# A change to a kernel

A Trainium2 kernel in raw Bass. Each change is traced through the code before it is run; then its result is given, and at the end why.

## The inputs

From the reference program:

~~~python
D_MODEL = 1024
BATCH = 1
SEQ = 2048
DEPTH = 1
DEC_BATCH = 8
DEC_SEQ = 8
PAST_LEN = 8192
PAGE_SIZE = 128
PLE_DIM = 256
NORM_EPS = 1e-6
GLA_HEADS = 4
GLA_DK = D_MODEL // 2 // GLA_HEADS
GLA_DV = D_MODEL // GLA_HEADS
GLA_KEY = GLA_HEADS * GLA_DK
GLA_VAL = GLA_HEADS * GLA_DV
GLA_LOWRANK = 16
GLA_TAU = 16.0
GLA_CHUNK = 64
DIL_GROUPS = ((128, 1), (512, 4), (2048, 16))
DIL_HEADS = 4
DIL_HD = 128
DIL_WIDTH = DIL_HEADS * DIL_HD
DIL_QKV = len(DIL_GROUPS) * DIL_WIDTH
IN_SPLITS = (GLA_KEY, GLA_KEY, GLA_VAL, GLA_VAL, GLA_LOWRANK,
             DIL_QKV, DIL_QKV, DIL_QKV, DIL_WIDTH, D_MODEL, D_MODEL)
IN_WIDTH = sum(IN_SPLITS)
kernel_name = "gla_dilated_window_gated_hybrid_step"
_drawn_inputs = setup_inputs
def setup_inputs(seed: int = 0) -> dict:
    key = jax.random.key(seed)
    ks = jax.random.split(key, 24)
    f32 = jnp.float32
    nrm = lambda k, shape, sc: jax.random.normal(k, shape, f32) * sc
    buf_len = [min(w, PAST_LEN) for (w, _) in DIL_GROUPS]
    return {
        "x_prompt": nrm(ks[0], (BATCH, SEQ, D_MODEL), 1.0),
        "x_sample": nrm(ks[1], (DEC_BATCH, DEC_SEQ, D_MODEL), 1.0),
        "state_gla": nrm(ks[2], (DEPTH, DEC_BATCH, GLA_HEADS, GLA_DK, GLA_DV), 1.0),
        "cache_kv_w128": nrm(ks[3], (DEPTH, DEC_BATCH, buf_len[0], 2, DIL_HEADS, DIL_HD), 1.0),
        "cache_kv_w512": nrm(ks[4], (DEPTH, DEC_BATCH, buf_len[1], 2, DIL_HEADS, DIL_HD), 1.0),
        "cache_kv_w2048": nrm(ks[5], (DEPTH, DEC_BATCH, buf_len[2], 2, DIL_HEADS, DIL_HD), 1.0),
        "p_prompt": nrm(ks[6], (DEPTH, BATCH, SEQ, PLE_DIM), 1.0),
        "p_sample": nrm(ks[7], (DEPTH, DEC_BATCH, DEC_SEQ, PLE_DIM), 1.0),
        "g_pre": 1.0 + nrm(ks[8], (DEPTH, D_MODEL), 0.02),
        "g_post": 1.0 + nrm(ks[9], (DEPTH, D_MODEL), 0.02),
        "w_in": nrm(ks[10], (DEPTH, D_MODEL, IN_WIDTH), D_MODEL ** -0.5),
        "w_gla_lr": nrm(ks[11], (DEPTH, GLA_LOWRANK, GLA_KEY), GLA_LOWRANK ** -0.5),
        "b_gla_lr": nrm(ks[12], (DEPTH, GLA_KEY), 0.02),
        "g_gla_norm": 1.0 + nrm(ks[13], (DEPTH, GLA_VAL), 0.02),
        "w_gla_branch": nrm(ks[14], (DEPTH, GLA_VAL, D_MODEL), GLA_VAL ** -0.5),
        "w_dil_branch": nrm(ks[15], (DEPTH, DIL_WIDTH, D_MODEL), DIL_WIDTH ** -0.5),
        "w_out": nrm(ks[16], (DEPTH, D_MODEL, D_MODEL), D_MODEL ** -0.5),
        "w_ple_proj": nrm(ks[17], (DEPTH, PLE_DIM, D_MODEL), PLE_DIM ** -0.5),
        "w_ple_gate": nrm(ks[18], (DEPTH, D_MODEL, D_MODEL), D_MODEL ** -0.5),
    }
def setup_inputs(seed=0):
    import zlib
    import numpy as np
    out = dict(_drawn_inputs(seed))
    spreads = {}
    factors = {'g_post': 4.255, 'b_gla_lr': 6.569, 'g_gla_norm': 4.157}
    for name, (base, spread) in spreads.items():
        noise = np.random.default_rng([zlib.crc32(name.encode()), seed]).standard_normal(out[name].shape)
        drawn = base * np.exp(spread * noise) if base else spread * noise
        out[name] = __import__('jax').numpy.asarray(drawn.astype(out[name].dtype))
    for name, factor in factors.items():
        out[name] = (out[name] * factor).astype(out[name].dtype)
    return out
~~~

## The kernel

This version passes the check below. Parts that the changes do not touch are left out, as marked.

~~~python
from contextlib import ExitStack
import math
import numpy as np
import concourse.bass as bass
from concourse import mybir
F32 = mybir.dt.float32
F16 = mybir.dt.float16
ALU = mybir.AluOpType
ACT = mybir.ActivationFunctionType
AX_X = mybir.AxisListType.X
P = 128
BANK = 512
D_MODEL = 1024
SEQ = 2048
DEC_BATCH = 8
DEC_SEQ = 8
SAMPLES = DEC_BATCH * DEC_SEQ
TOKENS = SEQ + SAMPLES
TOKEN_TILES = -(-TOKENS // P)
K_TILES = D_MODEL // P
NORM_EPS = 1e-6
HEADS = 4
GLA_DK = 128
# ... lines 24 to 49 left out
U_WIDTH = U_GB + D_MODEL
COLUMN_TILES = U_WIDTH // BANK
PIECE = 2
PIECES = K_TILES // PIECE
W_SCALE = 64.0
START = 1
def apart(eng):
    eng.nop(nofuse=True)
class Core:
# ... lines 59 to 64 left out
    def bind(self, ctx, prefix=""):
# ... lines 66 to 68 left out
        def sb(name, shape, dt=F32):
            return ctx.enter_context(nc.sbuf_tensor(prefix + name, shape, dt))
# ... lines 71 to 75 left out
        def banks(name):
            return [ctx.enter_context(nc.psum_tensor(f"{prefix}{name}{b}", [P, BANK], F32)) for b in range(8)]
# ... lines 78 to 80 left out
    before = np.where(j >= i, 0.0, MASKED)
# ... lines 82 to 88 left out
    for at in range(0, P, QUAD):
# ... lines 90 to 122 left out
SLOTS = 2
# ... lines 124 to 142 left out
def wait(eng, sem, n):
    if n > 0:
        eng.wait_ge(sem, n)
class Inputs:
# ... lines 147 to 151 left out
        self.x_prompt, self.x_sample, self.g_pre, self.identity, self.xn_hi, self.xn_lo, self.bank = \
# ... lines 153 to 174 left out
        self.lo_ready = one("lo_ready")
# ... lines 176 to 206 left out
        rows = self.rows(t)
# ... lines 208 to 212 left out
        rows = self.rows(t)
# ... lines 214 to 218 left out
    def scale(self, dve, t):
# ... lines 220 to 222 left out
        dve.scalar_tensor_tensor(out=self.tile(t), in0=self.tile(t), scalar=self.rstd[:self.rows(t), t:t + 1], in1=self.g[:self.rows(t), :],
                                 op0=ALU.mult, op1=ALU.mult).then_inc(self.scaled, 1)
    def place(self, t, c):
        n, rows = t * SLOTS + c, self.rows(t)
        ks = slice(c * K_TILES // SLOTS, (c + 1) * K_TILES // SLOTS)
        return n, self.bank[n % len(self.bank)][:, :].rearrange("p (k t) -> p k t", t=P)[:, :, :rows], ks, slice(t * P, t * P + rows)
    def turn(self, pe, t):
        rows = self.rows(t)
        pe.wait_ge(self.scaled, t + 1)
        for c in range(SLOTS):
            n, bank, ks, _ = self.place(t, c)
            wait(pe, self.lo_ready, n + 1 - len(self.bank))
# ... lines 235 to 237 left out
    def keep_hi(self, act, t, c):
        n, bank, ks, tokens = self.place(t, c)
        act.wait_ge(self.turned, n + 1)
        act.activation(self.xn_hi[:, ks, tokens], bank, ACT.Copy).then_inc(self.hi_ready, 1)
    def keep_lo(self, dve, t, c):
        n, bank, ks, tokens = self.place(t, c)
        dve.wait_ge(self.hi_ready, n + 1)
        dve.tensor_tensor(self.xn_lo[:, ks, tokens], bank, self.xn_hi[:, ks, tokens], ALU.subtract).then_inc(self.lo_ready, 1)
    def wait_read(self, sp, t):
        if t < self.FIRST:
            sp.wait_ge(self.turned, (t + 1) * SLOTS)
        else:
            sp.wait_ge(self.row_lo, t - self.FIRST + 1)
    def wait_turned(self, eng, t):
        n = t - self.FIRST
        eng.wait_ge(self.row_turned[n % 2], 32 * (n // 2 + 1))
    def wait_all(self, eng):
        eng.wait_ge(self.lo_ready, self.UNITS)
        for t in range(TOKEN_TILES - 2, TOKEN_TILES):
            self.wait_turned(eng, t)
    def split_hi(self, act, t):
        n, rows = t - self.FIRST, self.rows(t)
# ... lines 260 to 262 left out
        act.activation(self.row[n % 2][0][:rows, :], self.tile(t), ACT.Copy).then_inc(self.row_hi, 1)
    def split_lo(self, dve, t):
        n, rows = t - self.FIRST, self.rows(t)
# ... lines 266 to 268 left out
        n, rows = t - self.FIRST, self.rows(t)
        sp.wait_ge(self.row_lo, n + 1)
        for part, xn in enumerate((self.xn_hi, self.xn_lo)):
            sp.dma_start_transpose(xn[:, :, t * P:t * P + rows], self.row[n % 2][part][:rows, :]).then_inc(self.row_turned[n % 2], 16)
    def scalar(self, act, slot):
        t, half = divmod(slot, SLOTS)
# ... lines 275 to 285 left out
        t, half = divmod(slot, SLOTS)
# ... lines 287 to 297 left out
        t, half = divmod(slot, SLOTS)
# ... lines 299 to 301 left out
        t, half = divmod(slot, SLOTS)
# ... lines 303 to 306 left out
    def wait_half(self, pe, t, half):
        if t < self.FIRST:
            pe.wait_ge(self.lo_ready, t * SLOTS + half + 1)
        elif half == 0:
            self.wait_turned(pe, t)
class Stores:
    def __init__(self, sem):
        self.stored = [[sem(f"stored{e}{s}", start=0) for s in range(2)] for e in range(2)]
    def wait_projected(self, eng, tiles):
        for e in range(2):
            for s in range(2):
                wait(eng, self.stored[e][s], self.landed(e, s, tiles))
    def landed(self, e, s, tiles):
        return 16 * sum(2 if m % TOKEN_TILES == TOKEN_TILES - 1 else 1 for m in range(tiles) if m % 2 == e and m // 2 % 2 == s)
    def wait_tiles(self, eng, tiles):
        for e in range(2):
            for s in range(2):
                wait(eng, self.stored[e][s], self.landed(e, s, tiles * TOKEN_TILES))
class Gla:
# ... lines 326 to 360 left out
        self.S = [bank[2], bank[1]]
# ... lines 362 to 411 left out
    def done(self, eng):
        n = self.steps
        wait(eng, self.state_ready, n)
        for s in range(2):
            wait(eng, self.o_stored[s], n // 2 * 16)
        if self.carried:
            wait(eng, self.state_stored[0], 16)
        else:
            for s in range(2):
                wait(eng, self.state_stored[s], n // 2 * 16)
# ... lines 422 to 442 left out
        c, at = divmod(r - 2 + p, p)
        if at == 0 and 1 <= c < self.steps:
            self.load(q, c)
        c, at = divmod(r - p - 1, p)
# ... lines 447 to 504 left out
    def scalar(self, act, r):
        decays, prepare, attend, finish = self.parts(r)
        T, flat = self.T, self.flat
        if attend is not None:
# ... lines 509 to 511 left out
            act.activation(flat(self.k_endT[s]), self.KE[:T, :], ACT.Copy).then_inc(self.k_end_kept, 1)
        if decays is not None:
# ... lines 514 to 520 left out
            act.activation(flat(self.z), flat(self.z), ACT.Exp, scale=-1.0 / W_SCALE).then_inc(self.z_exp_ready, 1)
            act.wait_ge(self.z_exp_ready, c + 1)
            act.activation(flat(self.z), flat(self.z), ACT.Ln, bias=1.0).then_inc(self.z_log_ready, 1)
        if finish is not None:
# ... lines 525 to 528 left out
            act.activation(self.o[s][:, BANK:2 * BANK], self.O[1][:T, :], ACT.Copy).then_inc(self.o_kept, 1)
        if prepare is not None:
# ... lines 531 to 533 left out
            act.activation(flat(self.grow), flat(self.decay), ACT.Exp, scale=1.0 / GLA_TAU).then_inc(self.grow_ready, 1)
            act.wait_ge(self.to_end_ready, c + 1)
            act.activation(flat(self.end_decay), flat(self.to_end), ACT.Exp, scale=1.0 / GLA_TAU).then_inc(self.end_ready, 1)
            act.wait_ge(self.grow_ready, c + 1)
            act.activation(flat(self.shrink), flat(self.decay), ACT.Exp, scale=-1.0 / GLA_TAU).then_inc(self.shrink_ready, 1)
# ... lines 539 to 545 left out
    def vector(self, dve, r):
# ... lines 547 to 571 left out
        if decays is not None:
            c = decays
            dve.wait_ge(self.z_log_ready, c + 1)
            dve.scalar_tensor_tensor(out=flat(self.log_a), in0=flat(self.log_a), scalar=-1.0, in1=flat(self.z),
                                     op0=ALU.mult, op1=ALU.subtract).then_inc(self.log_a_ready, 1)
        if prepare is not None:
# ... lines 578 to 580 left out
            dve.tensor_tensor_scan(flat(decay), self.starts_sb[:, :], flat(self.log_a), 0.0,
                                   ALU.mult, ALU.add).then_inc(self.decay_ready, 1)
# ... lines 583 to 590 left out
            scale = GLA_DK ** -0.5
            if halves == 2:
                dve.scalar_tensor_tensor(out=self.q_late[:, :, :], in0=self.query(s, 1), scalar=scale, in1=grow[:, :, 1, :],
                                         op0=ALU.mult, op1=ALU.mult).then_inc(self.crossing_ready, 1)
# ... lines 595 to 599 left out
            if halves == 2:
                dve.tensor_tensor(self.k_early[:, :, :], self.key(s, 0), end_decay[:, :, 0, :], ALU.mult).then_inc(self.crossing_ready, 1)
# ... lines 602 to 608 left out
            dve.tensor_tensor(flat(self.k_inv), self.qk[s][:, HEADS:, :].rearrange("p h c -> p (h c)"), flat(self.shrink), ALU.mult).then_inc(self.scaled, 1)
class SampleGla:
# ... lines 611 to 614 left out
    def __init__(self, bind, bank, U, state_in, state_out, L, w_lr, b_lr, causal, starts, identity, OA):
# ... lines 616 to 618 left out
        tokens = [P, HEADS, DEC_BATCH, DEC_SEQ]
# ... lines 620 to 640 left out
        self.S = [bank[q][:, :GLA_DV] for q in range(4)]
# ... lines 642 to 671 left out
        i, at = divmod(r - self.FIRST, 2)
# ... lines 673 to 682 left out
    def done(self, eng):
        wait(eng, self.state_ready, self.STEPS)
        wait(eng, self.o_stored, DEC_BATCH * 16)
        wait(eng, self.state_stored, DEC_BATCH * 16)
# ... lines 687 to 759 left out
    def scalar(self, act, r):
        flat = self.flat
        if r == 0:
            act.wait_ge(self.z_made, 1)
            act.activation(flat(self.z), self.Z[:, :HEADS * SAMPLES], ACT.Abs).then_inc(self.z_abs_ready, 1)
            act.wait_ge(self.z_abs_ready, 1)
            act.activation(flat(self.z), flat(self.z), ACT.Exp, scale=-1.0).then_inc(self.z_exp_ready, 1)
            act.wait_ge(self.z_exp_ready, 1)
            act.activation(flat(self.z), flat(self.z), ACT.Ln, bias=1.0).then_inc(self.z_log_ready, 1)
        if r == 1:
            act.wait_ge(self.decay_ready, 1)
            act.activation(flat(self.grow), flat(self.decay), ACT.Exp, scale=1.0 / GLA_TAU).then_inc(self.grow_ready, 1)
            act.wait_ge(self.to_end_ready, 1)
            act.activation(flat(self.to_end), flat(self.to_end), ACT.Exp, scale=1.0 / GLA_TAU).then_inc(self.end_ready, 1)
            act.wait_ge(self.grow_ready, 1)
            act.activation(flat(self.decay), flat(self.decay), ACT.Exp, scale=-1.0 / GLA_TAU).then_inc(self.shrink_ready, 1)
        if r == 3:
            act.wait_ge(self.k_end_turned, 1)
            act.wait_ge(self.qk_turned, 1)
            for s in range(self.SETS):
                act.activation(self.turn[:, s * HEADS:(s + 1) * HEADS, :].rearrange("p n c -> p (n c)"), self.KE[s][:, :],
                               ACT.Copy).then_inc(self.k_end_kept, 1)
        i = self.step(r)
        if i is not None:
# ... lines 784 to 787 left out
            act.activation(self.o[:, h * GLA_DV:(h + 1) * GLA_DV], self.O, ACT.Copy).then_inc(self.o_kept, 1)
    def vector(self, dve, r):
        flat = self.flat
        if r == 0:
# ... lines 792 to 796 left out
            dve.tensor_tensor_scan(flat(self.decay), self.starts_sb[:, :], flat(self.log_a), 0.0, ALU.mult, ALU.add).then_inc(self.decay_ready, 1)
# ... lines 798 to 800 left out
        if r == 1:
# ... lines 802 to 811 left out
            dve.tensor_tensor(self.places(self.k_inv), k, self.decay[:, :, :, :], ALU.mult).then_inc(self.scaled, 1)
# ... lines 813 to 826 left out
class Windows:
# ... lines 828 to 885 left out
        at = T_DQ + g * WIDTH + h * HD
        q.dma_start(self.qT[s][:, :], self.UT[at:at + HD, :]).then_inc(self.q_loaded[s], 16)
    def queries(self, h, b, dil):
        at = b // dil * dil * SPAN + b % dil
# ... lines 890 to 893 left out
        at = U_DV + g * WIDTH + h * HD
# ... lines 895 to 905 left out
        h, at = divmod(r - 6 + BLOCKS, BLOCKS)
# ... lines 907 to 909 left out
        h, at = divmod(r - 5 - BLOCKS, BLOCKS)
# ... lines 911 to 920 left out
    def head_done(self, eng, g, h):
        eng.wait_ge(self.summed, (g * HEADS + h + 1) * BLOCKS)
        eng.wait_ge(self.stored[h % 2], self.moved(g, h))
    def read(self, eng):
        eng.wait_ge(self.summed, GROUPS * self.STEPS)
        eng.wait_ge(self.result_kept, GROUPS * self.STEPS)
# ... lines 927 to 969 left out
    def scalar(self, act, g, r):
        if 0 <= r < self.STEPS:
# ... lines 972 to 974 left out
            if g > 0:
# ... lines 976 to 980 left out
                act.activation(self.kT[:, b, :], self.TURN[:, 0:P], ACT.Copy).then_inc(self.turned_kept, 1)
            elif b == BLOCKS - 1:
                act.wait_ge(self.turned, self.turns(n + 1))
                act.activation(self.kT[:, h, :], self.TURN[:, 0:P], ACT.Copy).then_inc(self.turned_kept, 1)
# ... lines 985 to 991 left out
    def vector(self, dve, g, r):
        if 1 <= r < self.STEPS + 1:
# ... lines 994 to 1005 left out
            dve.tensor_scalar(self.result[h % 2][:, b, HD:HD + 1], self.top[n % 2][:, :], -SCALE, None,
                              ALU.mult).then_inc(self.top_ready, 1)
# ... lines 1008 to 1016 left out
class Samples:
    K_PIECES = [(0, 0, 1), (1, 0, 4), (2, 0, 4), (2, 4, 8)]
# ... lines 1019 to 1035 left out
        self.rows = [sb(f"sw_rows{s}", [P, self.PAIR, WIDTH]) for s in range(self.RING)]
# ... lines 1037 to 1073 left out
    def cached(self, c, part, p):
        g, low, high = self.K_PIECES[p]
        dil = WINDOWS[g][1]
        first = sum(b - a for _, a, b in self.K_PIECES[:p])
# ... lines 1078 to 1081 left out
        rows = slice(SEQ + c * DEC_SEQ, SEQ + (c + 1) * DEC_SEQ)
        for g, (tile, at) in enumerate(self.q_places):
# ... lines 1084 to 1097 left out
        rows = slice(SEQ + c * DEC_SEQ, SEQ + (c + 1) * DEC_SEQ)
# ... lines 1099 to 1120 left out
        last = len(self.K_PIECES)
# ... lines 1122 to 1154 left out
    def done(self, eng):
        for s in range(2):
            wait(eng, self.o_stored[s], DEC_BATCH // 2 * HEADS * 16)
# ... lines 1158 to 1233 left out
    def scalar(self, act, r):
# ... lines 1235 to 1237 left out
        for i in self.turned(u):
# ... lines 1239 to 1241 left out
            act.activation(self.kT[i % 2][:, :, :keys], self.KT[i % 2][:, :].rearrange("p (h k) -> p h k", h=HEADS)[:, :, :keys],
                           ACT.Copy).then_inc(self.k_kept.sem, 1)
# ... lines 1244 to 1257 left out
    def vector(self, dve, r):
# ... lines 1259 to 1266 left out
        i, at = divmod(u - self.FIRST, self.EVERY)
        if at == 0 and 0 <= i < self.STEPS:
            x = c * self.STEPS + i
            _, place, j, first = self.step_of(x)
# ... lines 1271 to 1274 left out
            dve.tensor_tensor(rows[:, :, :], self.kc[:, first:first + self.PAIR, :], rows[:, :, :], ALU.mult).then_inc(self.summing, 1)
# ... lines 1276 to 1279 left out
        if u == self.FLIP_SLOT:
# ... lines 1281 to 1293 left out
            dve.tensor_scalar(self.result[s][:, HD:HD + 1], self.top[:, :], -SCALE, None, ALU.mult).then_inc(self.top_ready.sem, 1)
# ... lines 1295 to 1313 left out
class Cutter:
# ... lines 1315 to 1347 left out
    def done(self, eng):
        wait(eng, self.stored, 32 * len(self.slices))
    def scalar(self, act, r):
        i = self.at(r)
        if i is not None:
# ... lines 1353 to 1356 left out
            act.activation(self.hi[:, :], self.raw[i % 2][:, :], ACT.Copy, scale=self.gain(i)).then_inc(self.hi_cut, 1)
    def vector(self, dve, r):
        i = self.at(r)
        if i is not None:
            dve.wait_ge(self.hi_cut, i + 1)
            dve.scalar_tensor_tensor(out=self.lo[:, :], in0=self.raw[i % 2][:, :], scalar=self.gain(i), in1=self.hi[:, :],
                                     op0=ALU.mult, op1=ALU.subtract).then_inc(self.lo_cut, 1)
    def start(self, pool):
# ... lines 1365 to 1367 left out
        pool.tensor_scalar(self.gains[:, :], self.gains[:, :], W_SCALE, None, ALU.mult).then_inc(self.gains_ready, 1)
# ... lines 1369 to 1371 left out
def after(eng, signal, n):
    if n > 0:
        eng.wait_ge(signal.sem, signal.base + n)
class Mix:
# ... lines 1376 to 1386 left out
    def __init__(self, near, sem, bank, U, OG, OA, x_prompt, x_sample, p_prompt, p_sample, cut_hi, cut_lo, first, slices, g_post, identity,
                 y_prompt, y_sample, staged):
        self.staged = staged
        self.U, self.OG, self.OA, self.x_prompt, self.x_sample, self.p_prompt, self.p_sample = U, OG, OA, x_prompt, x_sample, p_prompt, p_sample
        self.cut_hi, self.cut_lo, self.first, self.slices, self.g_post, self.identity = cut_hi, cut_lo, first, slices, g_post, identity
# ... lines 1392 to 1420 left out
        self.weights_loaded = {name: sem(f"mix_weights_loaded_{name}") for name in first}
# ... lines 1422 to 1508 left out
        rows, at = self.rows(t), self.at(t)
# ... lines 1510 to 1515 left out
        at = self.at(t)
# ... lines 1517 to 1528 left out
        rows = self.rows(t)
        after(sp, self.z_lo, 3 * (t + 1))
        after(sp, self.y_made, t)
        for part in range(2):
            sp.dma_start_transpose(self.zT[part][:, :, :rows], self.z_row[part][:rows, :]).then_inc(self.z_turned.sem, 16)
    def turn_pe(self, sp, t):
        rows = self.rows(t)
        after(sp, self.z_lo, 3 * (t + 1))
        after(sp, self.proj_made, t - 2)
        for part in range(2):
# ... lines 1539 to 1542 left out
        for part in range(2):
# ... lines 1544 to 1547 left out
        for part in range(2):
            sp.dma_start_transpose(self.hT[part][:, :self.wide(t) // P, :], self.h_row[part][:, :self.wide(t)]).then_inc(self.h_turned.sem, 16)
    def load_weights(self, q, name, tiles, cut):
        side, at = (0, self.first[name]) if name in self.FIRST_LOADS else (1, self.first[name] - self.split)
        n = self.slices[name]
        q.dma_start(tiles[side][:, at:at + n, :], cut[:, self.first[name]:self.first[name] + n, :]).then_inc(self.weights_loaded[name].sem, 16)
# ... lines 1554 to 1563 left out
    def queue_before(self, sp, slot, stores):
        if slot == self.LOAD_SLOT:
            stores.wait_tiles(sp, COLUMN_TILES - 4)
# ... lines 1567 to 1571 left out
        if slot == self.TURN_SLOT + 1:
# ... lines 1573 to 1575 left out
            stores.wait_projected(sp, (COLUMN_TILES - 1) * TOKEN_TILES + 1)
            self.load_gates(sp, 0)
        if slot == self.MERGE_SLOT + 1:
# ... lines 1579 to 1582 left out
            stores.wait_projected(sp, (COLUMN_TILES - 1) * TOKEN_TILES + 2)
# ... lines 1584 to 1630 left out
        rows = self.rows(t)
# ... lines 1632 to 1637 left out
    def norm_m(self, pool, t):
        rows, step = P, t * 3
# ... lines 1640 to 1655 left out
        pool.tensor_scalar(rstd[:rows, :], rstd[:rows, :], 1.0 / W_SCALE, None, ALU.mult).then_inc(self.rstd_m_ready.sem, 1)
# ... lines 1657 to 1661 left out
    def z_hi_half(self, act, t):
        rows = self.rows(t)
        after(act, self.z_ready, t + 1)
        after(act, self.z_turned, t * 32)
        act.activation(self.z_row[0][:rows, :GLA_VAL], self.oa[:rows, :, :].rearrange("p h c -> p (h c)"), ACT.Copy).then_inc(self.z_hi.sem, 1)
        act.activation(self.z_row[0][:rows, GLA_VAL:], self.dg[:rows, :, :].rearrange("p h c -> p (h c)"), ACT.Copy).then_inc(self.z_hi.sem, 1)
        after(act, self.pe_turned, t * 32)
        act.activation(self.pe_row[0][:rows, :], self.pe_in[:rows, :], ACT.Copy).then_inc(self.z_hi.sem, 1)
    def m_hi_half(self, act, t):
# ... lines 1671 to 1673 left out
        act.activation(self.m_row[0][:, :wide], self.ga[t % 2][:, :wide], ACT.Copy).then_inc(self.m_hi.sem, 1)
    def h_hi_half(self, act, t):
# ... lines 1676 to 1678 left out
        act.activation(self.h_row[0][:, :wide], self.x[t % 3][:, :wide], ACT.Copy).then_inc(self.h_hi.sem, 1)
    def ask(self, act, t):
        rows = self.rows(t)
# ... lines 1682 to 1684 left out
        rows = self.rows(t)
# ... lines 1686 to 1692 left out
        rows = self.rows(t)
# ... lines 1694 to 1708 left out
    def open_gate(self, act, t):
        after(act, self.gate_made, t + 1)
        after(act, self.y_ready, t)
        for n in range(2):
            made, part = self.half(t, self.G, n)
            act.activation(self.gate[:, part], made, ACT.Sigmoid, scale=1.0 / W_SCALE).then_inc(self.gate_ready.sem, 1)
# ... lines 1715 to 1751 left out
        rows = self.rows(t)
        for i, (part, whole) in enumerate(((slice(0, GLA_VAL), self.oa), (slice(GLA_VAL, GLA_VAL + WIDTH), self.dg))):
# ... lines 1754 to 1767 left out
        rows, base = self.rows(t), t * 2
# ... lines 1769 to 1778 left out
        rows, steps = self.rows(t), 8
# ... lines 1780 to 1801 left out
        rows = self.rows(t)
# ... lines 1803 to 1821 left out
    def add_out(self, dve, t):
# ... lines 1823 to 1828 left out
        for n in range(2):
            made, part = self.half(t, self.C, n)
            last = dve.scalar_tensor_tensor(out=self.scaled[:, part], in0=made, scalar=self.rstd_m[:, :], in1=g_post[:, part],
                                            op0=ALU.mult, op1=ALU.mult)
# ... lines 1833 to 1835 left out
    def add_ple(self, dve, t):
# ... lines 1837 to 1839 left out
        for n in range(2):
            made, part = self.half(t, self.B, n)
            last = dve.scalar_tensor_tensor(out=self.gate[:, part], in0=made, scalar=1.0 / W_SCALE, in1=self.gate[:, part],
                                            op0=ALU.mult, op1=ALU.mult)
# ... lines 1844 to 1881 left out
    def product(self, pe, out, parts, name, t):
        hi, lo = parts
        side, at = (0, self.first[name]) if name in self.FIRST_LOADS else (1, self.first[name] - self.split)
        w_hi, w_lo = self.w_hi[side], self.w_lo[side]
        after(pe, self.weights_loaded[name], 32)
        last = self.slices[name] - 1
        for k in range(last + 1):
            for i, (a, b) in enumerate(((hi, w_hi), (hi, w_lo), (lo, w_hi))):
                for n in range(2):
                    w = b[:, at + k, n * BANK:(n + 1) * BANK]
                    if not self.beside(t):
                        x, made = a[:, k, :], out[n][:, :]
                    else:
                        c, j = divmod(k, BANK // P) if name in ("out", "gate") else (0, k)
                        x, made = a[:, j, c * SAMPLES:(c + 1) * SAMPLES], out[0][n * SAMPLES:(n + 1) * SAMPLES, :]
                    made = pe.matmul(made, x, w, start=(k == 0 and i == 0), stop=(k == last and i == 2))
        return made
    def tensor_before(self, pe, slot):
        if slot == self.PRODUCT_SLOT:
            self.branches(pe, 0)
    def branches(self, pe, t):
        after(pe, self.z_turned, (t + 1) * 32)
        after(pe, self.products_gated, t)
        self.product(pe, self.A, self.zT, "gla", t)
        after(pe, self.ple_gated, t - 2)
        if t == 1:
            for e in range(2):
                pe.wait_ge(self.staged[e], COLUMN_TILES * TOKEN_TILES // 2)
        dil = [part[:, GLA_VAL // P:, :] for part in self.zT]
        self.product(pe, self.branch_bank(t), dil, "dil", t).then_inc(self.y_made.sem, 1)
    def tensor(self, pe, t):
        if self.has(t):
            self.branches(pe, t)
        if self.has(t - 1):
            after(pe, self.m_turned, t * 32)
            after(pe, self.out_scaled, t - 1)
            self.product(pe, self.C, self.mT, "out", t - 1).then_inc(self.out_made.sem, 1)
        if self.has(t - 2):
            after(pe, self.h_turned, (t - 1) * 32)
            after(pe, self.gate_ready, (t - 2) * 2)
            self.product(pe, self.G, self.hT, "gate", t - 2).then_inc(self.gate_made.sem, 1)
# ... lines 1923 to 1926 left out
def run_layer(core, a, U, UT, L, LS, WS, OG, OA, cut_hi, cut_lo, weights, first, slices, outs):
# ... lines 1928 to 1931 left out
    with ExitStack() as ctx:
        sb, sem, banks = core.bind(ctx)
        identity = sb("identity", [P, P])
        bank = banks("out")
        out, side = bank[0:3], bank[3:8]
        with ExitStack() as region:
            sb = core.bind(region)[0]
            sb("side", [P, SIDE_BYTES // 4])
            raw = [sb(f"raw{s}", [P, PIECE, BANK]) for s in range(2)]
            w_hi, w_lo = zip(*[[sb(f"w_{part}{s}", [P, K_TILES, BANK], F16) for part in ("hi", "lo")] for s in range(2)])
            xn_hi = sb("xn_hi", [P, K_TILES, TOKENS], F16)
            xn_lo = sb("xn_lo", [P, K_TILES, TOKENS], F16)
            stage = [[sb(f"stage{e}{s}", [P, BANK]) for s in range(2)] for e in range(2)]
# ... lines 1945 to 1947 left out
        with ExitStack() as region:
            cutter = Cutter((core.bind(region)[0], sem), weights, a["g_gla_norm"], cut_hi, cut_lo)
            with ExitStack() as part:
                early = core.bind(part)[0]
                glr = early("glr", [P, K_TILES, LOWRANK])
                glr_hi = early("glr_hi", [P, K_TILES, LOWRANK], F16)
                glr_lo = early("glr_lo", [P, K_TILES, LOWRANK], F16)
                lowrank = early("lowrank", [P, BANK])
                lowrank_last = early("lowrank_last", [LOWRANK + 1, SAMPLES])
                lowrank_hi = early("lowrank_hi", [P, BANK], F16)
                lowrank_lo = early("lowrank_lo", [P, BANK], F16)
# ... lines 1959 to 1961 left out
                inputs = Inputs((early, sem), side, a["x_prompt"], a["x_sample"], a["g_pre"], identity, xn_hi, xn_lo)
                raw_first = [early(f"raw_first{s}", [P, PIECE, BANK]) for s in range(2)]
                empty = early("empty", [SAMPLES, (GROUPS - 1) * HEADS, HD + 2])
# ... lines 1965 to 1974 left out
        staged = [sem(f"staged{e}", start=0) for e in range(2)]
        left = iter(inputs.left() + prompt_gla.left() + sample_gla.left() + windows.left())
# ... lines 1977 to 2001 left out
        lo_ready = sem("w_lo_ready", start=0)
        out_ready = [sem(f"out_ready{e}", start=0) for e in range(2)]
        copied = sem("copied", start=0)
        CHUNKS = SEQ // BANK
        LOWRANK_SLOT = TILE_SLOTS + 6
        ROWS = [P] * (TOKEN_TILES - 1) + [SAMPLES]
        HALF = BANK // 2
        RAW = len(raw)
        def raw_place(i):
            if RAW <= i < PIECES:
# ... lines 2012 to 2014 left out
        block = ctx.enter_context(nc.Block())
        def columns(n):
            return ORDER[n] + (LOWRANK if ORDER[n] >= W_LOWRANK else 0)
        def cut_at(n, t, half):
            return divmod(t - 1, 4)[0] if half == 0 and t % 4 == 1 and t < 4 * PIECES and n + 1 < COLUMN_TILES else None
        def load_raw(sp, i):
            n, p = divmod(i, PIECES)
            if n < COLUMN_TILES:
                if i >= PIECES:
                    sp.wait_ge(lo_ready, i - PIECES + 1 if i < PIECES + RAW else i - RAW + 1)
                buffer, loaded, _ = raw_place(i)
                sp.dma_start(buffer[:, :, :], w_view[:, p * PIECE:(p + 1) * PIECE, columns(n):columns(n) + BANK]).then_inc(loaded, 16)
        def side_queue(q, slot):
            if slot == GLA_SLOT - 6:
                q.wait_ge(lowrank_stored, (3 * (CHUNKS + 1) + 1) * 16)
                inputs.wait_all(q)
# ... lines 2031 to 2049 left out
        @block.sync
        def _(sp):
            for t in range(2):
                inputs.load(sp, t)
            inputs.load_g(sp)
            for i in range(PIECES):
                load_raw(sp, i)
            for t in range(2, inputs.RING):
                inputs.load(sp, t)
            for i in range(PIECES, PIECES + RAW):
# ... lines 2060 to 2063 left out
            sp.dma_start(decay[LOWRANK:LOWRANK + 1, :], a["b_gla_lr"]).then_inc(glr_loaded, 16)
            sp.wait_ge(empty_ready, 2)
            with nc.allow_non_contiguous_dma(reason="once"):
                sp.dma_start(OG[SEQ:TOKENS, 1:GROUPS, :], empty[:, :, :].rearrange("t (g h) c -> t g (h c)", h=HEADS)).then_inc(empty_stored, 16)
            for q in range(COLUMN_TILES * TILE_SLOTS):
                m, half = divmod(q, SLOTS)
                n, t = divmod(m, TOKEN_TILES)
                e, j = m % 2, m // 2
                p = cut_at(n, t, half)
                if p is not None:
                    load_raw(sp, PIECES * (n + 1) + p + RAW)
                inputs.queue(sp, q)
                if half == 1:
                    sp.wait_ge(staged[e], j + 1)
                    if ROWS[t] == P and ORDER[n] in TURNED:
                        group, block = divmod(t, BANK // P)
                        row = TURNED.index(ORDER[n]) * BANK + block * P
                        sp.dma_start(UT[row:row + P, group * BANK:(group + 1) * BANK], stage[e][j % 2][:, :]).then_inc(stored[e][j % 2], 16)
                    elif ROWS[t] == P:
                        sp.dma_start(U[t * P:(t + 1) * P, ORDER[n]:ORDER[n] + BANK], stage[e][j % 2][:, :]).then_inc(stored[e][j % 2], 16)
                    else:
                        for c in range(2):
                            at = ORDER[n] + c * HALF
                            sp.dma_start(U[SEQ:TOKENS, at:at + HALF], stage[e][j % 2][c * SAMPLES:(c + 1) * SAMPLES, :HALF]) \
                                .then_inc(stored[e][j % 2], 16)
                if q == LOWRANK_SLOT + 6:
                    sp.wait_ge(glr_kept, CHUNKS + 2)
                    rank = LOWRANK + 1
                    for i, (x, w) in enumerate(((lowrank_hi, decay_hi), (lowrank_lo, decay_hi), (lowrank_hi, decay_lo))):
                        rows = slice(i * rank, (i + 1) * rank)
                        for c in range(CHUNKS):
                            sp.dma_start(LS[rows, c * BANK:(c + 1) * BANK], x[c * QUAD:c * QUAD + rank, :]).then_inc(lowrank_stored, 16)
# ... lines 2096 to 2103 left out
            stores.wait_tiles(sp, COLUMN_TILES)
# ... lines 2105 to 2108 left out
        @block.gpsimd
        def _(pool):
            inputs.start(pool)
            for t in range(4):
                inputs.norm(pool, t)
# ... lines 2114 to 2118 left out
            for t in range(4, TOKEN_TILES):
                inputs.norm(pool, t)
# ... lines 2121 to 2126 left out
            def keep_rows(g):
                window = kv_prompt[g].shape[2]
                for part, column in ((0, U_DK), (1, U_DV)):
                    cols = slice(column + g * WIDTH, column + (g + 1) * WIDTH)
# ... lines 2131 to 2135 left out
            for q in range(ALL_SLOTS):
                n, at = divmod(q, TILE_SLOTS)
                if n >= 1 and at % 8 == 6 and pieces:
                    pool.wait_ge(lo_ready, min((n + 1) * PIECES + at // 8 + 1, COLUMN_TILES * PIECES))
                    count = 2 if at < TOKEN_TILES - 1 else 1
# ... lines 2141 to 2154 left out
                    mix.norm_a(pool, 1)
                if q == mix.THIRD_SLOT:
                    mix.norm_a(pool, 2)
            assert not pieces
            for t in range(1, mix.TURNS):
                mix.pool(pool, t)
            pool.wait_ge(copied, SHIFTS + (4 * GROUPS - 1) * 16)
        def cut_hi_piece(act, i):
            n, p = divmod(i, PIECES)
            buffer, loaded, landed = raw_place(i)
            act.wait_ge(loaded, landed)
            if n >= 2:
                last = (n - 1) * TOKEN_TILES - 1
                act.wait_ge(out_ready[last % 2], last // 2 + 1)
            act.activation(w_hi[n % 2][:, p * PIECE:(p + 1) * PIECE, :], buffer[:, :, :], ACT.Copy, scale=W_SCALE).then_inc(hi_ready, 1)
        def cut_lo_piece(dve, i):
            n, p = divmod(i, PIECES)
            part = slice(p * PIECE, (p + 1) * PIECE)
            dve.wait_ge(hi_ready, i + 1)
            dve.scalar_tensor_tensor(out=w_lo[n % 2][:, part, :], in0=raw_place(i)[0][:, :, :], scalar=W_SCALE, in1=w_hi[n % 2][:, part, :],
                                     op0=ALU.mult, op1=ALU.subtract).then_inc(lo_ready, 1)
        def move_out(eng, m, write):
            t = m % TOKEN_TILES
            e, j = m % 2, m // 2
            eng.wait_ge(out_ready[e], j + 1)
            wait(eng, stored[e][j % 2], stores.landed(e, j % 2, m))
            width = BANK if ROWS[t] == P else HALF
            write(stage[e][j % 2][:, :width], out[m % 3][:, :width]).then_inc(staged[e], 1)
        @block.scalar
        def _(act):
            for t in range(2):
                inputs.square(act, t)
            for i in range(PIECES):
                cut_hi_piece(act, i)
                if i < SLOTS:
                    inputs.keep_hi(act, 0, i)
            inputs.square(act, 2)
            for c in range(SLOTS):
                inputs.keep_hi(act, 1, c)
            inputs.square(act, 3)
            for q in range(ALL_SLOTS):
                m, half = divmod(q, SLOTS)
                n, t = divmod(m, TOKEN_TILES)
                if n < COLUMN_TILES:
                    p = cut_at(n, t, half)
                    if p is not None:
                        cut_hi_piece(act, PIECES * (n + 1) + p)
                    if half == 1 and m % 2 == 0:
                        move_out(act, m, lambda o, x: act.activation(o, x, ACT.Copy, scale=1.0 / W_SCALE))
                    if half == 1 and m == COLUMN_TILES * TOKEN_TILES - 1:
                        for i in range(2):
                            act.wait_ge(out_ready[i], COLUMN_TILES * TOKEN_TILES // 2)
                        mix.queue_weights(act)
                inputs.scalar(act, q)
                if q == LOWRANK_SLOT:
                    act.wait_ge(glr_loaded, 48)
                    act.activation(glr_hi[:, :, :], glr[:, :, :], ACT.Copy, scale=W_SCALE).then_inc(glr_cut, 1)
                if q == LOWRANK_SLOT + 4:
                    act.wait_ge(glr_kept, CHUNKS + 1)
                    act.activation(decay_hi[:, :], decay[:, :], ACT.Copy, scale=W_SCALE)
                    act.activation(lowrank_hi[:, :], lowrank[:, :], ACT.Copy).then_inc(glr_cut, 1)
                cutter.scalar(act, q - CUT_SLOT)
                prompt_gla.scalar(act, q - GLA_SLOT)
                for g in range(GROUPS):
                    windows.scalar(act, g, q - WINDOW_SLOTS[g])
# ... lines 2220 to 2224 left out
        @block.vector
        def _(dve):
            for t in range(2):
                inputs.scale(dve, t)
            for i in range(PIECES):
                cut_lo_piece(dve, i)
                if i < SLOTS:
                    inputs.keep_lo(dve, 0, i)
            for c in range(SLOTS):
                inputs.keep_lo(dve, 1, c)
            inputs.scale(dve, 2)
            for q in range(ALL_SLOTS):
                m, half = divmod(q, SLOTS)
                n, t = divmod(m, TOKEN_TILES)
                if n < COLUMN_TILES:
                    p = cut_at(n, t, half)
                    if p is not None:
                        cut_lo_piece(dve, PIECES * (n + 1) + p)
                    if half == 1 and m % 2 == 1:
                        move_out(dve, m, lambda o, x: dve.tensor_scalar(o, x, 1.0 / W_SCALE, None, ALU.mult))
                inputs.vector(dve, q)
                if q == LOWRANK_SLOT:
                    dve.wait_ge(glr_loaded, 48)
                    dve.wait_ge(glr_cut, 1)
                    dve.scalar_tensor_tensor(out=glr_lo[:, :, :], in0=glr[:, :, :], scalar=W_SCALE, in1=glr_hi[:, :, :],
                                             op0=ALU.mult, op1=ALU.subtract).then_inc(glr_cut, 1)
                if q == LOWRANK_SLOT + 3:
                    dve.wait_ge(ones_ready, 2)
                    dve.wait_ge(glr_made, 1)
                    for c in range(CHUNKS):
                        at = c * QUAD
                        dve.tensor_scalar(lowrank[at:at + LOWRANK, :], side[0][at:at + LOWRANK, :], 1.0 / W_SCALE, None, ALU.mult).then_inc(glr_kept, 1)
                    dve.tensor_scalar(lowrank_last[:LOWRANK, :], side[1][:LOWRANK, :SAMPLES], 1.0 / W_SCALE, None, ALU.mult).then_inc(glr_kept, 1)
                if q == LOWRANK_SLOT + 5:
# ... lines 2259 to 2261 left out
                    dve.scalar_tensor_tensor(out=decay_lo[:, :], in0=decay[:, :], scalar=W_SCALE, in1=decay_hi[:, :],
                                             op0=ALU.mult, op1=ALU.subtract).then_inc(glr_kept, 1)
# ... lines 2264 to 2277 left out
            for t in range(1, mix.TURNS):
                mix.vector(dve, t)
            mix.add_ple(dve, mix.TILES - 1)
        @block.tensor
        def _(pe):
            pe.wait_ge(inputs.identity_ready, 1)
            for t in range(2):
                inputs.turn(pe, t)
            for q in range(ALL_SLOTS):
# ... lines 2287 to 2308 stand in the diff
                                                     y[:, k, c * HALF:(c + 1) * HALF], start=first, stop=final)
                    if half == 1:
                        last.then_inc(out_ready[m % 2], 1)
                inputs.tensor(pe, q)
                if q == LOWRANK_SLOT + 2:
                    pe.wait_ge(glr_cut, 2)
                    inputs.wait_all(pe)
                    for k in range(K_TILES):
                        for i, (x, y) in enumerate(((glr_hi, xn_hi), (glr_hi, xn_lo), (glr_lo, xn_hi))):
                            first, final = k == 0 and i == 0, k == K_TILES - 1 and i == 2
                            for c in range(CHUNKS):
                                at = c * QUAD
                                pe.matmul(side[0][at:at + LOWRANK, :], x[:, k, :], y[:, k, c * BANK:(c + 1) * BANK], start=first, stop=final)
                            last = pe.matmul(side[1][:LOWRANK, :SAMPLES], x[:, k, :], y[:, k, SEQ:TOKENS], start=first, stop=final)
                    last.then_inc(glr_made, 1)
                prompt_gla.tensor(pe, q - GLA_SLOT)
# ... lines 2325 to 2331 left out
def build(nc, a, outs):
# ... lines 2333 to 2335 left out
    first = {name: sum(n for _, n in list(slices.items())[:i]) for i, name in enumerate(slices)}
    U = nc.dram_tensor("U", (TOKENS, U_WIDTH), F32).ap()
    UT = nc.dram_tensor("UT", (len(TURNED) * BANK, SEQ), F32).ap()
# ... lines 2339 to 2345 left out
    run_layer(Core(nc), a, U, UT, L, LS, WS, OG, OA, cut_hi, cut_lo, weights, first, slices, outs)
# ... lines 2347 to 2356 left out
def kernel(**inputs):
# ... lines 2358 to 2360 left out
    given = {name: np.ascontiguousarray(inputs[name]) for name in _INS} | constants()
# ... lines 2362 to 2369 left out
~~~

## The check

Each version is built for the chip and then run in the instruction-level simulator with its race detector on. The run must end, and the outputs must be finite and agree with the reference within bounds. A version can fail by a data race, a semaphore race, a deadlock, NaN or inf, wrong values, a read of memory that it has not written, or a refusal by the build. The simulator fills memory that was never written with NaN and refuses most reads of bytes that still belong to an earlier tile. The race detector takes semaphore waits and drains, with what follows from them, as order. Queue order serves between TensorE's matmuls and transposes, except in the row-tile case below; on another engine it does not order a compute instruction's write after an earlier compute instruction's read, whatever the distance. It also counts as data races, when nothing orders them, two engines on one PSUM bank and 32-partition quadrant, reads included; two matmuls from different row tiles of one tiling mode into one bank and quadrant; and two Pool instructions in which different Q7 cores both read or both write the same 16 partitions, the cores being counted from each operand's start partition. A wait on an engine's compute instruction covers its earlier compute instructions. Most reads of SBUF or PSUM bytes last written under another tensor's name are refused, padding included.

## Change 1, to the kernel above

~~~diff
--- before.py
+++ after.py
@@ -2287,22 +2287,24 @@
                 m, half = divmod(q, SLOTS)
                 n, t = divmod(m, TOKEN_TILES)
                 if n < COLUMN_TILES:
-                    if t == 0:
-                        pe.wait_ge(lo_ready, n * PIECES + (half + 1) * PIECES // SLOTS)
-                    if n == 0:
-                        inputs.wait_half(pe, t, half)
+                    if t == 0 and half == 0:
+                        pe.wait_ge(lo_ready, (n + 1) * PIECES)
+                    if n == 0 and half == 0:
+                        for i in range(SLOTS):
+                            inputs.wait_half(pe, t, i)
                     if half == 0 and m >= 3:
                         pe.wait_ge(staged[(m - 3) % 2], (m - 3) // 2 + 1)
                     rows, at, s = ROWS[t], t * P, n % 2
-                    for k in range(half * K_TILES // SLOTS, (half + 1) * K_TILES // SLOTS):
+                    part = slice(half * HALF, (half + 1) * HALF)
+                    for k in range(K_TILES) if rows == P else range(half * K_TILES // SLOTS, (half + 1) * K_TILES // SLOTS):
                         for i, (x, y) in enumerate(((xn_hi, w_hi[s]), (xn_hi, w_lo[s]), (xn_lo, w_hi[s]))):
                             first, final = k == 0 and i == 0, k == K_TILES - 1 and i == 2
                             if rows == P and ORDER[n] in TURNED:
                                 group, block = divmod(t, BANK // P)
-                                last = pe.matmul(out[m % 3][:, :], y[:, k, block * P:(block + 1) * P], x[:, k, group * BANK:(group + 1) * BANK],
-                                                 start=first, stop=final)
+                                tokens = slice(group * BANK + half * HALF, group * BANK + (half + 1) * HALF)
+                                last = pe.matmul(out[m % 3][:, part], y[:, k, block * P:(block + 1) * P], x[:, k, tokens], start=first, stop=final)
                             elif rows == P:
-                                last = pe.matmul(out[m % 3][:, :], x[:, k, at:at + P], y[:, k, :], start=first, stop=final)
+                                last = pe.matmul(out[m % 3][:, part], x[:, k, at:at + P], y[:, k, part], start=first, stop=final)
                             else:
                                 for c in range(2):
                                     last = pe.matmul(out[m % 3][c * rows:(c + 1) * rows, :HALF], x[:, k, at:at + rows],
~~~

### Trace

1. The diff, in order.
 - lo_ready wait: was at t == 0 in both halves with n*PIECES + 2 and + 4; now only at half 0 with (n+1)*PIECES.
 - `inputs.wait_half`: was called once per half when n == 0; now both calls come at half 0.
 - `part` is new: columns 0:256 or 256:512 of an `out` bank.
 - The k loop: full tiles run all 8 k in each half; the 64-row tile keeps 0..3, then 4..7.
 - TURNED branch: output `out[m % 3][:, part]`, moving operand `tokens`, 256 wide.
 - Plain branch: output `[:, part]`, moving operand `y[:, k, part]`.
 - The sample branch and the `out_ready` increment are unchanged.

2. Names and shapes. HALF = BANK // 2 = 256 is assigned in run_layer before the blocks. `part` and `tokens` are assigned in the PE function before use. The conditional in the `for` header parses as a choice between two ranges, so k runs 0..7 or over 4 values. For t = 5, TURNED: group = 1, block = 1, tokens are 512:768 then 768:1024. For t = 15: group 3, tokens 1536:1792 and 1792:2048, inside SEQ = 2048. In the plain branch, x is [128,128] stationary, y is [128,256] moving, and the output is [128,256] fp32, 1 KiB within one 2 KiB bank. These operands are legal.

3. Does each output element receive the same sum? Before: half 0 did k 0..3 over 512 columns and half 1 did k 4..7. Now half 0 sums 8*3 = 24 products into columns 0:256, and half 1 sums 24 into 256:512. Every element still gets 24 products in the same k, i order. Token column j of a turned output pairs with `group * BANK + j` in both halves. The values agree.

4. The start flag. `first` is true at k == 0, i == 0, now once in each half. The Trainium skill's PSUM page says the starting matmul clears bits of the whole bank across the quadrants it writes, data excepted. At half 1 the bits of columns 0:256 are cleared. Does any later matmul add into those columns? Half 0 had its `final` at k = 7, and half 1 writes only 256:512. The data of 0:256 stays. Columns 256:512 still hold the result of m-3; the half 1 start overwrites them, and its 23 later matmuls find the bits set by that start. No group is open while another starts in this bank.

5. The sample tile, m = 16 of a column. Half 0: k 0..3 with start at k = 0 for c = 0 and c = 1, on partitions 0:64 and 64:128, different quadrants. Half 1: k 4..7, no start, stop at k = 7. Its group remains open from slot 32 to 33 as before. Could the new code start something in that bank between? The next full tile is m = 17, in bank 17 % 3 = 2, against 16 % 3 = 1, and comes after half 1 anyway.

6. Bank reuse. `if half == 0 and m >= 3` waits for staged of m-3: m = 3 waits staged[0] >= 1, from move_out of m = 0; m = 4 waits staged[1] >= 1. This precedes both halves' writes. The readers wait `out_ready[e] >= j + 1`, which only the half 1 matmul increments. PE matmuls finish in issue order, so half 0 is covered. No reader meets a writer on one bank.

7. Weight reads. In half 0 all k are now read, so pieces 2 and 3 are needed at once. For n = 0 the wait is lo_ready >= 4; for n = 1 it is 8; each cut_lo waits for its hi_ready, so w_hi is covered too. Half 1 at t = 0 has no wait of its own, but the earlier one on the same queue already demanded all four pieces.

8. Can that earlier weight wait close a cycle? Before the loop DVE issues cut_lo 0..3, with keep_lo(0, 0..1) between. Those need `turned`, which PE issues through `inputs.turn` for tiles 0 and 1 before its slot 0. For column n+1, the pieces are cut at t = 1, 5, 9, 13, half 0, of column n. The last, at slot 26 of the column, stands behind move_out of tile 12 at most, whose matmuls PE has issued by slot 25. PE needs it only at slot 34. The raw buffer for it is loaded by SP, which waits on lower lo_ready values and staged of earlier tiles. No cycle.

9. Weight overwrite. Half 1 now reads k 0..3 of w[n % 2] as well, later than before. cut_hi for column n' >= 2 waits out_ready of `last = (n' - 1) * TOKEN_TILES - 1`. For n' = 2, last = 16, waiting out_ready[0] >= 9: the sample tile's half 1, the final reader of column 0. The DVE cut follows via hi_ready. Thus later reads within column 0 remain ahead of it.

10. Token waits in column 0, t < FIRST. Slot 2t now needs inputs.lo_ready >= 2t+1 and 2t+2, where the second formerly came at slot 2t+1. Reads of xn k 4..7 at slot 2t are therefore ordered; keep_lo follows keep_hi through hi_ready.

11. Does asking for 2t+2 a slot earlier hang? The bodies of `inputs.scalar`, `inputs.vector` and `inputs.tensor` are left out. Tiles 0 and 1 are kept before the loop. For later t, `turn` issues both c in one call, and the old slot 2t wait already needed its first half, so turn(t) stood before PE's slot 2t. On DVE, for odd t, slot 2t+1 starts with move_out(t), which needs PE's slot 2t+1, which formerly needed 2t+2. So keep_lo(t, 1) had to stand before that move_out. For even t, ACT has the corresponding move_out, constraining keep_hi(t, 1). What printed DVE waits could precede keep_lo(t, 1) there? Only move_outs of smaller m, whose matmuls PE has already issued. The remaining cut needs only its raw data and hi_ready, with n+1 = 1 having no out_ready wait. No dependency on PE's slot 2t appears.

12. Tiles from FIRST on. wait_half acts only for half == 0, so calling with i = 0, 1 gives one wait, at the same place: row_turned >= 32*(n//2+1). It covers both part DMAs, all 8 k, hi and lo. Half 1 formerly had no wait either. No new semaphore race arises.

13. TURNED in column 0 would read a whole token group before its tiles exist. ORDER is left out, but the old branch read all 512 tokens at slot 2t; the new one reads only a subset in half 0 and the rest later, so the requirement is never stronger.

14. Neighbours on PE: `inputs.tensor`, the lowrank products and `prompt_gla.tensor` write `side` banks 3..7, while this loop writes banks 0..2. The lowrank part has its own `glr_cut` and wait_all, so no removed wait served it. The count of out_ready is unchanged: one per m.

15. Forecast. The riskiest points are the second start in a bank holding finished columns, closed by half 0's complete k loop and disjoint `part`, and the earlier inputs.lo_ready wait, closed by the order that move_out forces. The latter leans partly on unprinted bodies. No fault is found, so the check should be passed.

Verdict before the run: it passes the check (chance of passing: 91 in 100).

### Result

The version passed the check. It also gave the right result on a Trainium2 chip.

## Why change 1 passed

A near version failed with a data race:

~~~text
PsumBankConflict: PSUM bank conflict (core 0): Activation READ(out0) and the earlier PE WRITE(out0) both use PSUM bank 0, partitions 0-31, and nothing orders them: the earlier instruction is PE instruction #60 and engine Activation is only synchronized with PE instructions through #40.
Prior Instruction I-12538 :  PE Matmult out=[dt.float32@out0_set+256:[[512, 128], [1, 256]]] in=[dt.float16@w_lo0_set+3328:[[4096, 128], [1, 256]], dt.float16@xn_hi_set+12672:[[16896, 128], [1, 128]]] start_tensor_calc=False stop_tensor_calc=False tile_size=(128, 128) tile_position=(0, 0) 
[cut]
~~~

From that version to this one (the hunks that bear on the fault; 4 others are left out):

~~~diff
--- before.py
+++ after.py
@@ -2175,10 +2174,11 @@
             dve.scalar_tensor_tensor(out=w_lo[n % 2][:, part, :], in0=raw_place(i)[0][:, :, :], scalar=W_SCALE, in1=w_hi[n % 2][:, part, :],
                                      op0=ALU.mult, op1=ALU.subtract).then_inc(lo_ready, 1)
-        def move_out(eng, i, m, write):
-            t, e, j = m % TOKEN_TILES, m % 2, m // 2
-            eng.wait_ge(out_ready[i], m + 1)
+        def move_out(eng, m, write):
+            t = m % TOKEN_TILES
+            e, j = m % 2, m // 2
+            eng.wait_ge(out_ready[e], j + 1)
             wait(eng, stored[e][j % 2], stores.landed(e, j % 2, m))
-            part = (slice(0, P), slice(i * HALF, (i + 1) * HALF)) if ROWS[t] == P else (slice(i * SAMPLES, (i + 1) * SAMPLES), slice(0, HALF))
-            write(stage[e][j % 2][part], out[m % 3][part]).then_inc(staged[i], 1)
+            width = BANK if ROWS[t] == P else HALF
+            write(stage[e][j % 2][:, :width], out[m % 3][:, :width]).then_inc(staged[e], 1)
         @block.scalar
         def _(act):
@@ -2200,9 +2200,9 @@
                     if p is not None:
                         cut_hi_piece(act, PIECES * (n + 1) + p)
-                    if half == 0 and t < TOKEN_TILES - 1 or half == 1 and t == TOKEN_TILES - 1:
-                        move_out(act, 0, m, lambda o, x: act.activation(o, x, ACT.Copy, scale=1.0 / W_SCALE))
+                    if half == 1 and m % 2 == 0:
+                        move_out(act, m, lambda o, x: act.activation(o, x, ACT.Copy, scale=1.0 / W_SCALE))
                     if half == 1 and m == COLUMN_TILES * TOKEN_TILES - 1:
                         for i in range(2):
-                            act.wait_ge(out_ready[i], COLUMN_TILES * TOKEN_TILES)
+                            act.wait_ge(out_ready[i], COLUMN_TILES * TOKEN_TILES // 2)
                         mix.queue_weights(act)
                 inputs.scalar(act, q)
@@ -2293,8 +2293,7 @@
                         for i in range(SLOTS):
                             inputs.wait_half(pe, t, i)
+                    if half == 0 and m >= 3:
+                        pe.wait_ge(staged[(m - 3) % 2], (m - 3) // 2 + 1)
                     rows, at, s = ROWS[t], t * P, n % 2
-                    if m >= 3:
-                        for i in range(2) if rows < P else (half,):
-                            pe.wait_ge(staged[i], m - 2)
                     part = slice(half * HALF, (half + 1) * HALF)
                     for k in range(K_TILES) if rows == P else range(half * K_TILES // SLOTS, (half + 1) * K_TILES // SLOTS):
@@ -2311,8 +2310,6 @@
                                     last = pe.matmul(out[m % 3][c * rows:(c + 1) * rows, :HALF], x[:, k, at:at + rows],
                                                      y[:, k, c * HALF:(c + 1) * HALF], start=first, stop=final)
-                                    if final:
-                                        last.then_inc(out_ready[c], 1)
-                    if rows == P:
-                        last.then_inc(out_ready[half], 1)
+                    if half == 1:
+                        last.then_inc(out_ready[m % 2], 1)
                 inputs.tensor(pe, q)
                 if q == LOWRANK_SLOT + 2:
~~~

The easiest place to break is a PSUM bank whose columns 0:256 are finished while TensorE fills columns 256:512. The hand-over line `if half == 1: last.then_inc(out_ready[m % 2], 1)` keeps it right. `move_out` waits `out_ready[e] >= j + 1`, so one engine reads the whole bank after both halves. Reuse waits for `staged` of m-3 at half 0.

The near version incremented `out_ready[half]` after each half of a full tile, and ACT ran `move_out(act, 0, m, ...)` at half 0. The message names that pair: an Activation read of `out0` against a TensorE write at `out0_set+256`. Offset 3328 in `w_lo0_set` is 6*512+256, and 12672 in `xn_hi_set` is 6*2112, so this is m = 0, half 1, k = 6. ACT was ordered only through #40, the write is #60. The columns are disjoint, but the bank and quadrant are the same. The message and the Trainium skill's PSUM page both give that rule; the page says such a collision raises a hardware error and can return wrong data. The near version on a chip: not run.

The sums hold because each full-tile half runs all 8 k, so the second start clears bits of finished columns, never their data. The weight wait `(n + 1) * PIECES` covers all four pieces.

The trace in hindsight. Step 6 decided it, with steps 3 and 4. Step 4, "Columns 256:512 still hold the result of m-3", fails at m = 19: tile 16 wrote only `:HALF`, so they hold m = 13; harmless. Step 13, "reads only a subset in half 0", is false: half 0 formerly read k 0..3 of 512 tokens and now reads k 0..7 of 256, so k 4..7 are needed earlier. `ORDER` is not printed, but the near version's message shows the plain branch at m = 0, with 256 columns of `w_lo0` moving over 128 tokens of `xn_hi`, so column 0 is not in `TURNED` there and the slip is harmless if `ORDER` and `TURNED` are the same in both versions. Steps 8, 11 and 14 lean on left-out bodies; which banks `prompt_gla` receives is a guess in 14. The simulator run settles that the earlier `inputs.lo_ready` and weight waits neither hang nor race there, and the chip run gave the right result.

To carry over. When a matmul is split by columns within one PSUM bank, check that the reader's semaphore is raised after the last matmul into that bank and quadrant, since disjoint columns do not separate two engines. Check too that each column range completes its k loop before another start in that bank and quadrant.
